# A change to a kernel

A Trainium2 kernel in Tile. Each change is traced through the code before it is run; then its result is given, and at the end why.

## The inputs

From the reference program:

~~~python
D_MODEL = 1024
BATCH = 1
SEQ = 512
DEPTH = 2
HEAD_DIM = 64
Q_BLOCK = 128
EPS = 1e-6
NEG_INF = -1e30
A_HEADS = 8
A_PATTERNS = ((128, 1), (512, 4), (2048, 16))
B_HEADS = 4
B_DK = 64
B_DV = 128
B_GATE_RANK = 16
B_GATE_TAU = 16.0
B_CHUNK = 64
C_HEADS = 8
C_KV_HEADS = 2
C_WINDOW = 128
D_HEADS = 8
D_Q_RANK = 384
D_KV_RANK = 256
D_NOPE = 64
D_ROPE = 32
D_V = 64
ROPE_BASE = 10000.0
D_FF = -(-8 * D_MODEL // (3 * 256)) * 256
L0_IN_SIZES = (A_HEADS * HEAD_DIM, A_HEADS * HEAD_DIM, A_HEADS * HEAD_DIM,
               B_HEADS * B_DK, B_HEADS * B_DK, B_HEADS * B_DV, B_HEADS * B_DV, B_GATE_RANK)
L0_IN = sum(L0_IN_SIZES)
L0_MIX = A_HEADS * HEAD_DIM + B_HEADS * B_DV
L1_IN_SIZES = (C_HEADS * HEAD_DIM, C_KV_HEADS * HEAD_DIM, C_KV_HEADS * HEAD_DIM,
               D_Q_RANK, D_KV_RANK, D_ROPE)
L1_IN = sum(L1_IN_SIZES)
L1_MIX = C_HEADS * HEAD_DIM + D_HEADS * D_V
N_EVEN = (DEPTH + 1) // 2
N_ODD = DEPTH // 2
GRID_W = 64
CTX_LEN = 256
N_MIXERS = 2
def setup_inputs(seed=0):
    out = dict(first_inputs(seed))
    for name, value in second_inputs(seed + 1).items():
        if name != "x":
            out[name + "_2"] = value
    return out
def setup_inputs(seed=0):
    import zlib
    import numpy as np
    out = dict(_drawn_inputs(seed))
    spreads = {}
    factors = {'norm_ffn_post': 3.097,
     'gla_norm': 3.304,
     'mla_q_norm': 8.0,
     'mla_kv_norm': 7.469,
     'ctx_2': 2.899,
     'c_ctx_2': 3.631,
     'norm1_g_2': 2.757,
     'norm2_g_2': 3.103,
     'ga_b_in_2': 8.0,
     'ga_ln_g_2': 8.0,
     'ga_ln_b_2': 8.0,
     'ga_b_s_2': 5.233,
     'ga_b_out_2': 8.0,
     'rw_w1_2': 8.0,
     'rw_w2_2': 8.0,
     'rw_a0_2': 3.274,
     'rw_a1_2': 6.447,
     'rw_a2_2': 6.36,
     'rw_k_k_2': 172.128,
     'rw_k_a_2': 2.945,
     'rw_ln_g_2': 6.78,
     'rw_ln_b_2': 62.059,
     'moe_b_grp_2': 8.0,
     'moe_b_exp_2': 8.0,
     'swa_sinks': 24.155}
    for name, (base, spread) in spreads.items():
        noise = np.random.default_rng([zlib.crc32(name.encode()), seed]).standard_normal(out[name].shape)
        drawn = base * np.exp(spread * noise) if base else spread * noise
        out[name] = jnp.asarray(drawn.astype(out[name].dtype))
    for name, factor in factors.items():
        out[name] = (out[name] * factor).astype(out[name].dtype)
    return out
~~~

## The kernel

This version passes the check below. Parts that the changes do not touch are left out, as marked.

~~~python
import math
from contextlib import ExitStack
import numpy as np
import concourse.bacc as bacc
import concourse.bass as bass
import concourse.tile as tile
from concourse import bass_utils, mybir
F32 = mybir.dt.float32
F32R = mybir.dt.float32r
I32 = mybir.dt.int32
U32 = mybir.dt.uint32
AF = mybir.ActivationFunctionType
OP = mybir.AluOpType
AX = mybir.AxisListType
PSUM = bass.MemoryType.PSUM
DRAM = bass.MemoryType.DRAM
P = 128
D = 1024
KD = D // P
T = 512
NT = T // P
CT = 256
TA = T + CT
# ... lines 24 to 42 left out
def consts():
# ... lines 44 to 68 left out
    cs, sn = np.cos(ang), np.sin(ang)
# ... lines 70 to 89 left out
    rs = np.ones((P, 1024))
# ... lines 91 to 98 left out
    bs = np.zeros((P, D))
# ... lines 100 to 102 left out
    sp, tp = np.arange(P)[:, None] % 64, np.arange(64)[None, :]
# ... lines 104 to 143 left out
class Kern:
    def __init__(self, nc, tc, ctx, io):
        self.nc, self.tc, self.ctx, self.io = nc, tc, ctx, io
# ... lines 147 to 149 left out
    def pool(self, name, bufs=1, space=None, ctx=None, side=None):
# ... lines 151 to 175 left out
        self.bias = {}
# ... lines 177 to 180 left out
    def carr(self, name):
        a, b = self.ccols[name]
        return self.io["cst"][:, a:b]
    def pvc(self, name, i=0, n=1):
        a = self.pcols[name] + i
        return self.pv[:, a : a + n]
# ... lines 187 to 189 left out
    def wload(self, src, nk, cols, pre=None):
# ... lines 191 to 193 left out
        L = self.wp.tile([P, 8, 256], F32R, tag="wL", name="wL", bufs=2)
# ... lines 195 to 226 left out
    def gemm_n(self, w, c0, c1, x, evac, ntile, tag="mm"):
        K = w.shape[0]
# ... lines 229 to 244 left out
        pp = self.pp.tile([P, 512], F32, tag="tp", name="sqp")
# ... lines 246 to 255 left out
        ms = self.pp.tile([P, 512], F32, tag="tp", name="msp")
# ... lines 257 to 282 left out
                ps = self.pp.tile([P, 512], F32, tag="tp", name="tps")
# ... lines 284 to 303 left out
            ps = self.pp.tile([P, 512], F32, tag="tp", name="ptps")
# ... lines 305 to 314 left out
    def attn_head(self, score, tables, scale, init, ranges, sink, v_of, out):
# ... lines 316 to 336 left out
        for kb, a, b, pt, i in self.head_pv(plist, v_of, out, ranges):
# ... lines 338 to 340 left out
            else:
                for q in range(a // P, b // P):
                    st = list(ranges(q))[0] == kb
# ... lines 344 to 375 left out
    def ffn(self, l):
        nc, io = self.nc, self.io
        nf = FF // P
        with ExitStack() as c:
            gp = self.pool(f"ffn{l}", ctx=c)
            g = gp.tile([P, nf, T], F32, name="ffng")
            with ExitStack() as c2:
                hp = self.pool(f"hffn{l}", ctx=c2)
# ... lines 384 to 403 left out
    def gemm_k(self, w, g, evac, pool, evac_c=None):
# ... lines 405 to 407 left out
        for half in range(2):
# ... lines 409 to 411 left out
            for k in range(nk):
# ... lines 413 to 418 left out
                for j in range(4):
                    lh, ll = WH[:, k % 4, j * P : (j + 1) * P], WL[:, k % 4, j * P : (j + 1) * P]
                    self.mm3(ps[j], lh, ll, gH[:, :T], gL[:, :T], k == 0, k == nk - 1)
                    if ntok > T:
                        o = pc[j // 2][:, (j % 2) * 256 : (j % 2) * 256 + 256]
                        st = k == 0 and j % 2 == 0
# ... lines 425 to 435 left out
        L = v(self.wp.tile([P, 8, 256], F32R, tag="wL", name="wL", bufs=2))
# ... lines 437 to 439 left out
    def mix_even(self, oT):
        nc, io = self.nc, self.io
        w = io["ab_w_in"]
        with ExitStack() as c:
# ... lines 444 to 448 left out
            G = gp.tile([P, NT, 512], F32, name="Gr")
            gl = gp.tile([16, T], F32, name="glow")
            with ExitStack() as c2:
# ... lines 452 to 455 left out
                hp = self.pool("hmix", ctx=c2)
# ... lines 457 to 500 left out
    def gla(self, qb, kb, vb, G, gl, oT):
        nc, io, wk = self.nc, self.io, self.wk
        with ExitStack() as c:
# ... lines 504 to 506 left out
            reset = ap.tile([P, 1024], F32, name="reset")
# ... lines 508 to 548 left out
                ps = self.pp.tile([P, 512], F32, tag="tp", name="k2ps")
# ... lines 550 to 552 left out
            S = ap.tile([P, 2, 8, P], F32, name="glaS")
            for n in range(7):
                for p in range(2):
                    ps = self.pp.tile([P, 512], F32, tag="tp", name="dsps")
# ... lines 557 to 623 left out
                ps = self.pp.tile([P, 512], F32, tag="tp", name="obps")
# ... lines 625 to 629 left out
    def mix_odd(self, oT):
        nc, io = self.nc, self.io
        w = io["cd_w_in"]
        with ExitStack() as c:
# ... lines 634 to 642 left out
            sp = self.pool("swaio", ctx=c1)
# ... lines 644 to 647 left out
            with ExitStack() as c2:
                hp = self.pool("hmix1", ctx=c2)
# ... lines 650 to 663 left out
                ps = self.pp.tile([P, 512], F32, tag="tp", name="cvps")
# ... lines 665 to 693 left out
    def mla(self, cq, ckv, kr, oT):
        nc, io, wk = self.nc, self.io, self.wk
        with ExitStack() as c:
# ... lines 697 to 715 left out
            ps = self.pp.tile([P, 512], F32, tag="tp", name="krps")
# ... lines 717 to 739 left out
            scale = 96.0 ** -0.5
# ... lines 741 to 761 left out
                sw = self.pp.tile([P, 512], F32, tag="tp", name="swps")
# ... lines 763 to 779 left out
    def ada_setup(self):
# ... lines 781 to 783 left out
        self.cs = mp.tile([P, KD, 32], F32, name="cs")
# ... lines 785 to 789 left out
    def ada(self, l, pool):
        nc = self.nc
        bias = self.pvc("ada_b_2", 48 * l, 48)
# ... lines 793 to 838 left out
    def gmlp(self):
        nc, io = self.nc, self.io
        NA = TA // P
        with ExitStack() as c:
            sp = self.pool("gmsmall", ctx=c)
            g1 = self.mod_gain(sp, 0, "norm1_g_2", 1, "g1")
            r = self.rstd_all(TA)
            rs = {}
            for i, a, b in self.spans(TA):
                rs[i] = sp.tile([P, b - a], F32, name=f"rs{i}")
# ... lines 849 to 853 left out
            with ExitStack() as c1:
                vp = self.pool("gmv", ctx=c1, side="right")
                v = vp.tile([P, NA, 2048], F32, name="gv")
                with ExitStack() as c2:
                    hp = self.pool("gmh1", ctx=c2)
# ... lines 859 to 871 left out
                tp = self.pool("gmt", ctx=c1, side="right")
                for t in range(NA):
                    st = tp.tile([P, 4, 6], F32, tag="bns", name="bns", bufs=2)
# ... lines 875 to 885 left out
                for q in range(4):
                    bs = tp.tile([P, 512], F32, tag="gbs", name="gbs", bufs=1)
# ... lines 888 to 899 left out
                            ps = self.pp.tile([P, 512], F32, tag="tp", name="gmps")
# ... lines 901 to 910 left out
            with ExitStack() as c2:
                hp = self.pool("gmh2", ctx=c2)
# ... lines 913 to 931 left out
    def moe(self, l, ntok, last):
        nc, io = self.nc, self.io
# ... lines 934 to 938 left out
        with ExitStack() as c:
            dp = self.pool(f"moedram{l}", space=DRAM, ctx=c)
# ... lines 941 to 944 left out
            sp = self.pool(f"moesmall{l}", ctx=c)
# ... lines 946 to 951 left out
            slots = sp.tile([1, 32], I32, name="slots")
# ... lines 953 to 998 left out
        nc, io = self.nc, self.io
# ... lines 1000 to 1017 left out
            ps = self.pp.tile([P, 512], F32, tag="tp", name="bxps")
# ... lines 1019 to 1036 left out
        ps = self.pp.tile([P, 512], F32, tag="tp", name="bhps")
# ... lines 1038 to 1055 left out
    def route(self, l, ntok, rp, hnat, tab, W, iA, iB, slots, ovt, caps, n128, n64):
        nc, io = self.nc, self.io
        V = nc.vector
# ... lines 1059 to 1102 left out
        def new(*shape, dt=F32):
# ... lines 1104 to 1120 left out
        ge, sg = new(nt, 4), new(nt)
        V.tensor_tensor(ge, gl, bcl(gm, 4), OP.subtract)
        nc.scalar.activation(ge, ge, AF.Exp)
        V.tensor_reduce(sg, ge, axis=AX.X, op=OP.add)
# ... lines 1125 to 1152 left out
        pre = new(nt + 1, 32)
# ... lines 1154 to 1223 left out
    def weighted(self, bp, ybuf, W, t, o):
        nc = self.nc
        y = bp.tile([P, 2, D], F32, tag="yy", name="yy", bufs=2)
        nc.sync.dma_start(y, ybuf[t * 2 * P : (t + 1) * 2 * P, :].rearrange("(p k) d -> p k d", k=2))
        nc.scalar.activation(o, y[:, 0, :], AF.Copy, scale=W[:, t, 0:1])
        nc.vector.scalar_tensor_tensor(o, y[:, 1, :], W[:, t, 1:2], o, OP.mult, OP.add)
    def combine(self, l, nt, bp, ybuf, W):
        nc = self.nc
        o = [bp.tile([P, D], F32, name=f"moeo{t}") for t in range(nt)]
        for t in range(nt):
            self.weighted(bp, ybuf, W, t, o[t])
        for d in range(KD):
            for i, a, b in self.spans(nt * P):
                ps = self.pp.tile([P, 512], F32, tag="tp", name="cops")
# ... lines 1238 to 1242 left out
    def final_prep(self, l, sp):
        nc = self.nc
        self.xn = sp.tile([P, NT, D], F32, name="xnat")
        for t in range(NT):
            for h in range(2):
                ps = self.pp.tile([P, 512], F32, tag="tp", name="fnps")
# ... lines 1249 to 1251 left out
        self.gbc = sp.tile([P, D], F32, name="gbc")
        for h in range(2):
            ps = self.pp.tile([P, 512], F32, tag="tp", name="gbps")
            for j in range(4):
                dg = sp.tile([P, P], F32, tag="dg", name="dg", bufs=2)
# ... lines 1257 to 1259 left out
        self.fg = sp.tile([P, D], F32, name="fg")
        nc.gpsimd.dma_start(self.fg, self.io["final_g"].to_broadcast((P, D)))
    def final(self, l, sp, bp, ybuf, W):
        nc = self.nc
        for t in range(NT):
            o = bp.tile([P, D], F32, tag="fo", name="fo", bufs=2)
# ... lines 1266 to 1269 left out
            jk = bp.tile([P, D], F32, tag="y", name="fjk", bufs=2)
            nc.scalar.activation(jk, o, AF.Square, accum_out=ss)
            nc.scalar.activation(ss, ss, AF.Sqrt, bias=self.bias["eps"], scale=1.0 / D)
            nc.vector.reciprocal(ss, ss)
            nc.vector.scalar_tensor_tensor(o, o, ss, self.fg, OP.mult, OP.mult)
            nc.sync.dma_start(self.io["out"][t * P : (t + 1) * P, :], o)
    def rwkv(self):
# ... lines 1277 to 1289 stand in the diff
            for n, t in R.items():
                self.dump(f"rw_{n}", t)
            self.xctx.close()
            with ExitStack() as c1:
                self.rwkv_scan(c1, R, dr)
            with ExitStack() as c1:
# ... lines 1296 to 1299 left out
                nc.sync.dma_start(self.xT.rearrange("p d t -> p (d t)"), dr["x"])
                for d in range(KD):
                    nc.sync.dma_start(y[:, d, :], dr["y"][d * P : (d + 1) * P, :])
# ... lines 1303 to 1308 left out
    def shift_sub(self, eng, xx, h, d0, d1, a, b, step, row):
# ... lines 1310 to 1313 left out
        if step < 0:
            eng.tensor_tensor(x4[:, :, :, s:], h4[:, :, :, : row - s], h4[:, :, :, s:], OP.subtract)
            edge = slice(0, s)
        else:
            eng.tensor_tensor(x4[:, :, :, : row - s], h4[:, :, :, s:], h4[:, :, :, : row - s], OP.subtract)
            edge = slice(row - s, row)
        eng.tensor_scalar(x4[:, :, :, edge], h4[:, :, :, edge], -1.0, None, OP.mult)
    def rwkv_project(self, c, R, dr):
        nc, io = self.nc, self.io
        hp = self.pool("rwh", ctx=c)
        self.wk = self.pool("rwwk", ctx=c)
# ... lines 1325 to 1330 stand in the diff
        r = self.rstd_all(TA)
        for d in range(KD):
            for i, a, b in self.spans(TA):
                t = self.wk.tile([P, 512], F32, tag="hn", name="hn", bufs=2)
                self.mod_h(t[:, : b - a], r, g1, 1, 0, d, i, a, b)
                nc.scalar.activation(h[:, d, a:b], t[:, : b - a], AF.Identity, bias=self.mod(1, 0, d, i))
# ... lines 1337 to 1340 left out
        nc.sync.dma_start(dr["x"], self.xT.rearrange("p d t -> p (d t)"))
        def mixed(j, ntok):
            out = []
            for d in range(KD):
                m = self.wk.tile([P, TA], F32, tag="mx", name="mx", bufs=2)
                nc.vector.scalar_tensor_tensor(
                    m[:, :ntok], xx[:, d, :ntok], self.pvc("rw_mu_2", 8 * j + d), h[:, d, :ntok], OP.mult, OP.add
                )
                H = hp.tile([P, TA], F32R, tag="mH", name="mH", bufs=9)
                L = hp.tile([P, TA], F32R, tag="mL", name="mL", bufs=9)
                self.split(H[:, :ntok], L[:, :ntok], m[:, :ntok])
                out.append((H, L))
            return out
        def weights(views, m):
            raw = hp.tile([P, KD, P], F32, tag="pw", name="pw", bufs=2)
            H = hp.tile([P, KD, P], F32R, tag="pH", name="pH", bufs=2)
            L = hp.tile([P, KD, P], F32R, tag="pL", name="pL", bufs=2)
# ... lines 1358 to 1361 left out
        def product(views, m, x, ntok):
            H, L = weights(views, m)
            out = []
            for t0 in range(0, ntok, T):
# ... lines 1366 to 1372 left out
                out.append((ps, t0, n))
            return out
        def full(j, w, name, ntok, extra=None):
            x = mixed(j, ntok)
            for f in range(KD):
                st = hp.tile([P, TA], F32, tag="st", name="st", bufs=3)
                for ps, t0, n in product([(0, w[:, f * P : (f + 1) * P])], P, x, ntok):
                    nc.scalar.activation(st[:, t0 : t0 + n], ps[:, :n], AF.Copy)
                nc.sync.dma_start(dr[name][f * P : (f + 1) * P, :], st[:, :ntok])
                if extra is not None:
                    extra(f, st)
        ss = self.pp.tile([P, 512], F32, tag="ss", name="ss")
        ss2 = self.pp.tile([P, 512], F32, tag="ss2", name="ss2")
        def squares(f, st):
            sq = self.wk.tile([P, TA], F32, tag="ksq", name="ksq", bufs=2)
            nc.scalar.activation(sq, st, AF.Square, scale=self.pvc("rw_k_k_2", f))
            for o, a, b in ((ss, 0, T), (ss2, T, TA)):
# ... lines 1390 to 1397 stand in the diff
        full(3, io["rw_wv"], "v", TA)
# ... lines 1399 to 1404 stand in the diff
        for a, b in ((0, 128), (128, 160)):
            ((ps, _, _),) = product([(0, io["rw_g1"][:, a:b])], b - a, x, T)
            sg = self.wk.tile([P, TA], F32, tag="ksq", name="rwsg", bufs=2)
            nc.scalar.activation(sg[: b - a, :T], ps[: b - a, :], AF.Sigmoid)
            raw = hp.tile([P, KD, P], F32, tag="pw", name="pw", bufs=2)
            wH = hp.tile([P, KD, P], F32R, tag="pH", name="pH", bufs=2)
            wL = hp.tile([P, KD, P], F32R, tag="pL", name="pL", bufs=2)
            nc.sync.dma_start(raw[: b - a], io["rw_g2"][a:b, :].rearrange("p (k f) -> p k f", f=P))
            gate.append((b - a, sg, raw, wH, wL))
        parts = []
        for n, sg, raw, wH, wL in gate:
            H = hp.tile([P, TA], F32R, tag="mH", name="mH", bufs=9)
            L = hp.tile([P, TA], F32R, tag="mL", name="mL", bufs=9)
            self.split(H[:n, :T], L[:n, :T], sg[:n, :T])
            self.split(wH[:n], wL[:n], raw[:n])
            parts.append((n, H, L, wH, wL))
        for f in range(KD):
            ps = self.pp.tile([P, 512], F32, tag="mm", name="mmps")
            for i, (n, H, L, wH, wL) in enumerate(parts):
                self.mm3(ps, wH[:n, f], wL[:n, f], H[:n, :T], L[:n, :T], i == 0, i == 1)
            st = hp.tile([P, TA], F32, tag="st", name="st", bufs=3)
            nc.scalar.activation(st[:, :T], ps, AF.Copy)
            nc.sync.dma_start(dr["g"][f * P : (f + 1) * P, :], st[:, :T])
    def rwkv_scan(self, c, R, dr):
        _RwkvScan(self, c, R, dr).run()
    def run(self):
# ... lines 1431 to 1435 left out
        with ExitStack() as cx:
# ... lines 1437 to 1440 left out
            with ExitStack() as c:
                self.wp = self.pool("wts2", ctx=c)
                self.wk = self.pool("work4", ctx=c)
                self.pp = _Tagged(self.pool("ps2", space=PSUM, ctx=c), {"mm": 4, "sc": 2, "tp": 2})
# ... lines 1445 to 1453 left out
class _RwkvScan:
    NSCAN = 36
    def __init__(self, K, c, R, dr):
        self.K, self.R, self.dr = K, R, dr
        self.nc, self.io = K.nc, K.io
        self.sp = K.pool("rws", ctx=c)
        self.dp = K.pool("rwsd", space=DRAM, ctx=c)
        self.pp = _Tagged(K.pool("rwps", space=PSUM, ctx=c), {"ry": 2, "u": 1, "s": 1, "aa": 2, "tp": 2})
        self.kap = math.exp(-0.5)
        self.cur = {}
    def t(self, shape, tag, bufs=1, dt=F32):
        return self.sp.tile([P, *shape], dt, tag=tag, name=tag, bufs=bufs)
    def ps(self, tag="tp"):
        return self.pp.tile([P, 512], F32, tag=tag, name=f"rw{tag}ps")
    def run(self):
        self.setup()
# ... lines 1470 to 1480 stand in the diff
            for i, _ in enumerate(self.scan(p)):
                goal = total * (i + 1) / self.NSCAN
                while done < goal:
                    w = next(fill, None)
                    if w is None:
                        break
                    done += w
# ... lines 1488 to 1510 stand in the diff
        self.mask = one("mask", 256)
        self.flip = one("flip", P)
        self.blk1 = one("blk1", P)
        self.reset = one("reset", 256)
        for t, n in ((self.mask, "rwmask"), (self.flip, "flip"), (self.blk1, "blk1")):
            nc.sync.dma_start(t, K.carr(n))
        nc.sync.dma_start(self.reset, K.carr("reset")[:, :256])
        self.wb = one("wb", 32)
        nc.vector.tensor_scalar(self.wb[:, :16], K.pvc("rw_w0_2", 0, 16), 0.5, None, OP.mult)
        nc.vector.tensor_scalar(self.wb[:, 16:], K.pvc("rw_a0_2", 0, 16), 0.5, None, OP.mult)
        self.ka = one("ka", 2, 8)
        nc.vector.tensor_scalar(self.ka[:, 0, :], K.pvc("rw_k_a_2", 0, 8), 0.5, None, OP.mult)
        nc.vector.tensor_scalar(self.ka[:, 1, :], K.pvc("rw_k_a_2", 0, 8), -0.5, 1.0, OP.mult, OP.add)
        x = K.xT.rearrange("p d t -> p (d t)")
        self.AAx = [x[:, i * 1536 : (i + 1) * 1536].rearrange("p (i t) -> p i t", t=64) for i in range(2)]
        self.Lt = x[:, 3072:4096].rearrange("p (s t) -> p s t", t=32)
        self.XTs = [one(f"XT{i}", 24, 64) for i in range(2)]
# ... lines 1528 to 1536 stand in the diff
    def base(self, u, z):
        return T if u == 0 else (256 * (u - 1) if z == 0 else 256 * (2 - u))
    def lane(self, t, u, z):
        a = self.base(u, z)
        v = t[:, a : a + 256].rearrange("p (j i) -> p j i", i=64)
        return v if z == 0 else v[:, ::-1, ::-1]
    def load_pre(self, p):
# ... lines 1544 to 1625 stand in the diff
                for z in range(2):
                    for j in range(4):
# ... lines 1628 to 1650 stand in the diff
            for q in range(2):
                r0 = 64 * (1 - q) + 32 * b
                nc.sync.dma_start(
                    d1[48 * b + 24 * q : 48 * b + 24 * q + 24].rearrange("i s t -> s i t"),
                    AAx[r0 : r0 + 32, :, 32 * b : 32 * b + 32],
                )
        nc.sync.dma_start(self.Lt[:96], d1)
    def subst(self, p):
        G, X, Lt = self.nc.gpsimd, self.X, self.Lt
        tmp = self.t([32, 32], "isub").rearrange("p s t -> p (s t)")
        G.memset(X[:96], 0.0)
        G.tensor_copy(X[:96].rearrange("p s t -> p (s t)")[:, 0::33], self.K.ones[:96, :32])
        yield 0
        for j in range(31, 0, -1):
            n = 32 - j
            o = tmp[:96, : j * n].rearrange("p (s t) -> p s t", t=n)
            G.tensor_tensor(
                o, Lt[:96, :j, j : j + 1].to_broadcast((96, j, n)),
                X[:96, j : j + 1, j:].to_broadcast((96, j, n)), OP.mult,
            )
            G.tensor_tensor(X[:96, :j, j:], X[:96, :j, j:], o, OP.add)
            yield 0
        Xo = self.cur[p]["Xo"] = self.t([32, 32], "isub")
        G.tensor_copy(Xo[:48], X[:48].rearrange("p s t -> p t s"))
        yield 0
    def back(self, p):
        nc = self.nc
        d2 = self.dp.tile([96, 32, 32], F32, tag="d2", name="rwd2", bufs=2)
        d3 = self.dp.tile([48, 32, 32], F32, tag="d3", name="rwd3", bufs=2)
        nc.sync.dma_start(d2, self.X[:96])
        nc.sync.dma_start(d3, self.cur[p].pop("Xo")[:48])
        XT = self.cur[p]["XT"] = self.XTs[p % 2]
        XoP = self.cur[p]["XoP"] = self.t([24, 32], "XoP")
        for q in range(2):
            r0 = 64 * (1 - q)
            nc.sync.dma_start(XoP[r0 : r0 + 32], d3[24 * q : 24 * q + 24].rearrange("i s t -> s i t"))
            for b in range(2):
                rows = slice(r0 + 32 * b, r0 + 32 * b + 32)
                nc.sync.dma_start(
                    XT[rows, :, 32 * b : 32 * b + 32],
                    d2[48 * b + 24 * q : 48 * b + 24 * q + 24].rearrange("i s t -> s i t"),
                )
    def merge(self, p):
        nc, L = self.nc, self.cur[p]
        A, PE = nc.scalar, nc.tensor
        XT, XoP, AAx = L["XT"], L.pop("XoP"), self.AAx[p % 2]
        for half in range(2):
            ps = self.ps()
            for i in range(12):
                for q in range(2):
                    r0 = 64 * (1 - q)
                    PE.matmul(
                        ps[r0 + 32 : r0 + 64, i * 32 : i * 32 + 32], AAx[r0 : r0 + 32, half * 12 + i, 32:],
                        XoP[r0 : r0 + 32, half * 12 + i, :], start=True, stop=True, skip_group_check=True,
                    )
                if i % 6 == 5:
                    yield 0.6
            for r1 in (32, 96):
                A.activation(
                    XoP[r1 : r1 + 32, half * 12 : half * 12 + 12].rearrange("p i t -> p (i t)"), ps[r1 : r1 + 32, :384], AF.Copy
                )
        for half in range(2):
            ps = self.ps()
            for i in range(12):
                for q in range(2):
                    r0 = 64 * (1 - q)
                    PE.matmul(
                        ps[r0 : r0 + 32, i * 32 : i * 32 + 32], XoP[r0 + 32 : r0 + 64, half * 12 + i, :],
                        XT[r0 + 32 : r0 + 64, half * 12 + i, 32:], start=True, stop=True, skip_group_check=True,
                    )
                if i % 6 == 5:
                    yield 0.6
            for q in range(2):
                r0 = 64 * (1 - q)
                A.activation(
                    XT[r0 : r0 + 32, half * 12 : half * 12 + 12, 32:],
                    ps[r0 : r0 + 32, :384].rearrange("p (i t) -> p i t", t=32), AF.Copy,
# ... lines 1728 to 1778 stand in the diff
            mk = (
                self.mask[:, :128].rearrange("p (q i) -> p q i", q=2).unsqueeze(1).to_broadcast((P, 2, 2, 64)),
                self.mask[:, 192:].unsqueeze(1).unsqueeze(1).to_broadcast((P, 2, 2, 64)),
            )
            for z in range(2):
                for h in range(2):
                    q = slice(64 * h, 64 * h + 64)
                    ps = self.ps("aa")
                    for j in range(4):
                        w = BK[q, 4 * z + j].rearrange("p s i -> p (s i)")
                        if lat:
                            PE.matmul(
                                ps[:, j * P : (j + 1) * P], w, AR[q, 4 * z + j].rearrange("p s i -> p (s i)"),
                                start=True, stop=True, skip_group_check=True,
                            )
                        else:
                            o = j * P + 64 * (1 - j % 2)
                            PE.matmul(ps[:, o : o + 64], w, AR[q, 4 * z + j, 0], start=True, stop=True, skip_group_check=True)
                    pv = ps.rearrange("p (m x i) -> p m x i", m=2, i=64)
                    V.tensor_tensor(AAk[:, 2 * z + h], pv[:, :, 1:3, :], mk[0], OP.mult)
# ... lines 1799 to 1805 stand in the diff
                    PE.transpose(ps[:, j * P : (j + 1) * P], BK[:, 4 * z + j].rearrange("p s i -> p (s i)"), K.ident)
# ... lines 1807 to 1813 stand in the diff
                src = v if z == 0 else vrev
                for m in range(2):
                    PE.transpose(ps[:, (2 * z + m) * P : (2 * z + m + 1) * P], src[:, a + m * P : a + (m + 1) * P], K.ident)
            p4 = ps.rearrange("p (z m f) -> p z m f", z=2, m=2)
            for i in range(2):
                A.activation(UV[:, :, i::2, :], p4, AF.Copy)
            L["UV"].append(UV)
            yield 0.45
            return AAk, UV
        def intra(u, AAk, UV):
            ps = self.ps()
            for z in range(2):
                for h in range(2):
                    for j in range(4):
                        m, pr = j // 2, j % 2
                        o = (2 * z + m) * P + 64 * h
                        PE.matmul(
                            ps[64 * (1 - pr) : 64 * (1 - pr) + 64, o : o + 64],
                            AAk[:, 2 * z + h, m, pr, :], UV[:, z, j, 64 * h : 64 * h + 64],
                            start=True, stop=True, skip_group_check=True,
                        )
                yield 0.85
# ... lines 1836 to 1860 stand in the diff
        XT = L["XT"]
        yn = L["yn"] = self.t([2, 2, 2, P], "yn")
        st = sp_ = None
        for u in range(3):
            AR, BKn, UV, AAr, Pc = (L[n][u] for n in ("AR", "BKn", "UV", "AAr", "P"))
            for j in range(4):
                m, q = j // 2, j % 2
                Vh = slice(64 * q, 64 * q + 64)
                Uh = slice(64 * (1 - q), 64 * (1 - q) + 64)
                last = u == 2 and j == 3
                rhs, rz = UV[Uh, :, j, :], self.rz[q]
                if st is not None:
                    ry = self.ps("ry")
                    for z in range(2):
                        if u:
                            PE.matmul(
                                ry[:, z * P : (z + 1) * P], AR[:, 4 * z + j].rearrange("p s i -> p (s i)"), st[:, z, :],
                                start=z == 0, stop=True, skip_group_check=True,
                            )
                        else:
                            PE.matmul(
                                ry[Uh, z * P : (z + 1) * P], AR[:, 4 * z + j, 0], st[:, z, :],
                                start=z == 0, stop=True, skip_group_check=True,
                            )
                    V.tensor_tensor(rz[Uh], ry[Uh, :256].rearrange("p (z f) -> p z f", z=2), rhs, OP.add)
                else:
                    V.tensor_copy(rz[Uh], rhs)
                yield 1
                up = self.ps("u")
                for z in range(2):
                    for h in range(2):
                        PE.matmul(
                            up[Uh, z * P + 64 * h : z * P + 64 * h + 64], XT[:, u * 8 + z * 4 + h * 2 + m, :],
                            rz[:, z, 64 * h : 64 * h + 64], start=True, stop=True, skip_group_check=True,
                        )
                A.activation(rhs, up[Uh, :256].rearrange("p (z f) -> p z f", z=2), AF.Copy)
                yield 1
                if not last:
                    for z in range(2):
                        for h in range(2):
                            PE.matmul(
                                self.sps[64 * h : 64 * h + 64, z * P + 64 * h : z * P + 64 * h + 64],
                                BKn[:, 4 * z + j, 64 * h : 64 * h + 64], UV[:, z, j, 64 * h : 64 * h + 64],
                                start=True, stop=True, skip_group_check=True,
                            )
                    new = self.t([2, P], "S")
                    for z in range(2):
                        pc = Pc[:, 4 * z + j : 4 * z + j + 1]
                        if st is None:
                            V.tensor_scalar(new[:, z], self.sps[:, z * P : (z + 1) * P], pc, None, OP.mult)
# ... lines 1911 to 1914 left out
                    st = new
# ... lines 1916 to 1930 left out
    def out(self, p):
        nc, K = self.nc, self.K
        V, A, PE = nc.vector, nc.scalar, nc.tensor
        L = self.cur.pop(p)
# ... lines 1935 to 1937 left out
        ps = self.ps()
# ... lines 1939 to 1943 left out
        bs = self.t([8, 6], "gbs")
        mv = self.t([8, 2], "gmv")
        rs = self.t([2, 8], "grs")
# ... lines 1947 to 1962 left out
        ps = self.ps()
# ... lines 1964 to 1966 left out
        A.activation(yT, ps, AF.Identity, scale=K.pvc("rw_ln_g_2", p), bias=K.pvc("rw_ln_b_2", p))
# ... lines 1968 to 1973 left out
        self.pool, self.bufs = pool, bufs
    def tile(self, shape, dt, tag, name):
        return self.pool.tile(shape, dt, tag=tag, name=name, bufs=self.bufs[tag])
# ... lines 1977 to 2019 left out
    io, feed = {"ccols": ccols}, {}
# ... lines 2021 to 2023 left out
        io[n] = nc.dram_tensor(f"in_{n}_dram", a.shape, mybir.dt.from_np(a.dtype), kind="ExternalInput").ap()
# ... lines 2025 to 2029 left out
~~~

## The check

Each version is built for the chip and then run in the instruction-level simulator with its race detector on. The run must end, and the outputs must be finite and agree with the reference within bounds. A version can fail by a data race, a semaphore race, a deadlock, NaN or inf, wrong values, a read of memory that it has not written, or a refusal by the build. The simulator fills memory that was never written with NaN and refuses most reads of bytes that still belong to an earlier tile. Tile gives a tile its slot at its first write; tiles of one tag take their slots in the order in which the code first writes them, while other ready work may be reordered; a deadlock over slots is found when the kernel is built.

## Change 1, to the kernel above

~~~diff
--- before.py
+++ after.py
@@ -1277,13 +1277,12 @@
         nc, io = self.nc, self.io
         with ExitStack() as c:
             dp = self.pool("rwdram", space=DRAM, ctx=c)
-            dr = {n: dp.tile([D, TA if n in "kv" else T], F32, name=f"rw_{n}") for n in ("r", "k", "v", "g", "y")}
+            dr = {n: dp.tile([D, TA if n in "kvq" else T], F32, name=f"rw_{n}") for n in ("r", "k", "v", "q", "g", "y")}
             dr["x"] = dp.tile([P, KD * T], F32, name="rw_x")
             sp = self.pool("rwsmall", ctx=c)
             R = {
                 "tw": sp.tile([P, TA], F32, name="rw_tw"),
                 "ah": sp.tile([P, TA], F32, name="rw_ah"),
-                "rs": sp.tile([16, TA], F32, name="rw_rs"),
             }
             with ExitStack() as c1:
                 self.rwkv_project(c1, R, dr)
@@ -1325,6 +1324,9 @@
         self.pp = _Tagged(self.pool("rwps1", space=PSUM, ctx=c), {"mm": 4, "ss": 1, "ss2": 1, "tp": 2})
         h = hp.tile([P, KD, TA], F32, name="rwhh")
         xx = hp.tile([P, KD, TA], F32, name="rwxx")
+        rs = hp.tile([16, TA], F32, name="rwrs")
+        bsel = hp.tile([16, D], F32, name="rwbsel")
+        nc.gpsimd.dma_start(bsel, self.carr("bsel")[:16, :])
         hsel = hp.tile([P, KD, 16], F32, name="rwhsel")
         nc.gpsimd.dma_start(hsel, self.carr("hsel").rearrange("p (d h) -> p d h", h=16))
         g1 = self.mod_gain(hp, 1, "norm1_g_2", 1, "rwg1")
@@ -1390,8 +1392,8 @@
                 nc.tensor.matmul(o[:16, : b - a], hsel[:, f, :], sq[:, a:b], start=f == 0, stop=f == KD - 1)
         full(2, io["rw_wk"], "k", TA, squares)
         for o, a, b in ((ss, 0, T), (ss2, T, TA)):
-            nc.scalar.activation(R["rs"][:, a:b], o[:16, : b - a], AF.Sqrt, bias=self.bias["kkeps"][:16, :])
-        nc.vector.reciprocal(R["rs"], R["rs"])
+            nc.scalar.activation(rs[:, a:b], o[:16, : b - a], AF.Sqrt, bias=self.bias["kkeps"][:16, :])
+        nc.vector.reciprocal(rs, rs)
         x = mixed(1, TA)
         for ps, t0, n in product([(0, io["rw_w1"][0]), (64, io["rw_w1"][1])], P, x, TA):
             nc.scalar.activation(R["tw"][:, t0 : t0 + n], ps[:, :n], AF.Tanh)
@@ -1399,6 +1401,16 @@
         x = mixed(4, TA)
         for ps, t0, n in product([(0, io["rw_a1"][0]), (64, io["rw_a1"][1])], P, x, TA):
             nc.scalar.activation(R["ah"][:, t0 : t0 + n], ps[:, :n], AF.Copy)
+        for f in range(KD):
+            st = hp.tile([P, TA], F32, tag="st", name="st", bufs=3)
+            nc.sync.dma_start(st, dr["k"][f * P : (f + 1) * P, :])
+            for a, b in ((0, T), (T, TA)):
+                ps = self.pp.tile([P, 512], F32, tag="tp", name="kkps")
+                nc.tensor.matmul(ps[:, : b - a], bsel[:, f * P : (f + 1) * P], rs[:, a:b], start=True, stop=True)
+                nc.vector.scalar_tensor_tensor(
+                    st[:, a:b], st[:, a:b], self.pvc("rw_k_k_2", f), ps[:, : b - a], OP.mult, OP.mult
+                )
+            nc.sync.dma_start(dr["q"][f * P : (f + 1) * P, :], st)
         full(0, io["rw_wr"], "r", T)
         x = mixed(5, T)
         gate = []
@@ -1470,11 +1482,13 @@
         drain = lambda *gs: sum(w for g in gs for w in g)
         for p in range(2):
             self.load_pre(p)
-            drain(self.pre(p), self.subst(p))
             if p == 0:
                 self.load_prep(0)
+            total = drain(self.pre(p))
+            if p == 0:
+                drain(self.subst(0))
                 self.back(0)
-        total = drain(self.prep(0)) + 14
+        total += drain(self.prep(0), self.merge(0)) + 4
         for p in range(8):
             fill = self.filler(p)
             done = 0
@@ -1488,23 +1502,28 @@
             drain(fill)
         drain(self.out(7))
     def filler(self, p):
+        if p + 1 < 8:
+            self.load_prep(p + 1)
         if p + 2 < 8:
             self.load_pre(p + 2)
-        if p + 1 < 8:
-            self.load_prep(p + 1)
         if p:
             yield from self.out(p - 1)
         if p + 1 < 8:
-            self.back(p + 1)
-        if p + 2 < 8:
-            yield from self.pre(p + 2)
-        if p + 1 < 8:
-            inv = self.subst(p + 2) if p + 2 < 8 else iter(())
+            inv = self.subst(p + 1)
             for w in self.prep(p + 1):
                 yield w
                 next(inv, None)
+                next(inv, None)
             for _ in inv:
                 pass
+            self.back(p + 1)
+            mrg = self.merge(p + 1)
+            if p + 2 < 8:
+                for i, w in enumerate(self.pre(p + 2)):
+                    yield w
+                    if i > 3:
+                        yield next(mrg, 0)
+            yield from mrg
     def setup(self):
         nc, K = self.nc, self.K
         one = lambda n, *s: self.sp.tile([P, *s], F32, name=f"rw{n}")
@@ -1528,9 +1547,9 @@
         for t in self.XTs:
             nc.gpsimd.memset(t, 0.0)
         self.X = one("X", 32, 32)
-        self.lora = [[one(f"lora{i}{n}", 2, P) for n in "wa"] for i in range(2)]
+        self.lora = [one(f"lora{n}", 2, P) for n in "wa"]
         self.rz = [one(f"rz{i}", 2, P) for i in range(2)]
-        for t in (*self.rz, *self.lora[0], *self.lora[1]):
+        for t in (*self.rz, *self.lora):
             nc.gpsimd.memset(t, 0.0)
         self.sps = self.ps("s")
         nc.vector.memset(self.sps, 0.0)
@@ -1544,82 +1563,85 @@
         nc = self.nc
         rows = slice(p * P, (p + 1) * P)
         L = self.cur[p] = {}
-        L["k"] = self.t([TA], "ink", 2)
-        nc.sync.dma_start(L["k"], self.dr["k"][rows, :])
-        for i, n in enumerate(("w2", "a2")):
-            L[n] = self.lora[p % 2][i]
+        for n, w in (("k", TA), ("q", TA), ("r", T)):
+            L[n] = self.t([w], f"in{n}")
+            nc.sync.dma_start(L[n], self.dr[n][rows, :])
+        for n, t in zip(("w2", "a2"), self.lora):
             for z in range(2):
                 q = slice(64 * z, 64 * z + 64)
-                nc.sync.dma_start(L[n][q, z, :], self.io[f"rw_{n}"][q, rows])
-        L["bs"] = self.sp.tile([16, P], F32, tag="inbs", name="inbs", bufs=1)
-        nc.sync.dma_start(L["bs"], self.K.carr("bsel")[:16, rows])
+                nc.sync.dma_start(t[q, z, :], self.io[f"rw_{n}"][q, rows])
     def load_prep(self, p):
-        nc = self.nc
-        rows = slice(p * P, (p + 1) * P)
-        for n, w in (("v", TA), ("r", T)):
-            self.cur[p][n] = self.t([w], f"in{n}")
-            nc.sync.dma_start(self.cur[p][n], self.dr[n][rows, :])
-    def decay(self, p, u, full):
-        nc, R, L = self.nc, self.R, self.cur[p]
-        V, A, PE = nc.vector, nc.scalar, nc.tensor
-        f2 = lambda t: t.rearrange("p j i -> p (j i)")
-        th = self.t([2, 2, 256], "th")
-        for z in range(2):
-            ps = self.ps()
-            a = self.base(u, z)
-            PE.matmul(ps[:, :256], L["w2"][:, z, :], R["tw"][:, a : a + 256], start=True, stop=True)
-            PE.matmul(ps[:, 256:], L["a2"][:, z, :], R["ah"][:, a : a + 256], start=True, stop=True)
-            for i in range(2):
-                o = th[:, i, z, :]
-                A.activation(
-                    o if z == 0 else o[:, ::-1], ps[:, i * 256 : i * 256 + 256], AF.Tanh,
-                    bias=self.wb[:, 16 * i + 8 * z + p : 16 * i + 8 * z + p + 1], scale=0.5,
-                )
-        thw = th[:, 0].rearrange("p z (j i) -> p z j i", i=64)
-        tha = th[:, 1].rearrange("p z (j i) -> p z j i", i=64)
-        sg = self.t([2, 4, 64], "sg")
-        cs = self.t([2, 4, 64], "cs")
-        E3 = self.t([2, 4, 64], "E3")
-        V.tensor_scalar(sg, thw, 0.5, 0.5, OP.mult, OP.add)
-        for z in range(2):
-            V.tensor_tensor_scan(f2(cs[:, z]), self.reset, f2(sg[:, z]), 0.0, OP.mult, OP.add)
-        V.tensor_tensor(sg, cs, sg, OP.subtract)
-        A.activation(E3, cs, AF.Exp, scale=self.kap)
-        A.activation(sg, sg, AF.Exp, scale=-self.kap)
-        if full:
-            A.activation(cs, cs, AF.Exp, scale=-self.kap)
-        return tha, sg, cs, E3
-    def removal(self, p, u, tha, E1, a_of):
-        V, kkn = self.nc.vector, self.cur[p]["kkn"]
-        bb = self.t([2, 4, 64], "bb")
-        for z in range(2):
-            o = a_of(z)
-            V.scalar_tensor_tensor(bb[:, z], tha[:, z], 1.0, self.lane(kkn, u, z), OP.add, OP.mult)
-            V.scalar_tensor_tensor(
-                o, self.lane(kkn, u, z).rearrange("p (m q) i -> p m q i", q=2), -1.0,
-                E1[:, z].rearrange("p (m q) i -> p m q i", q=2), OP.mult, OP.mult,
-            )
-        return bb
+        v = self.cur[p]["v"] = self.t([TA], "inv")
+        self.nc.sync.dma_start(v, self.dr["v"][p * P : (p + 1) * P, :])
     def pre(self, p):
         nc, K, R, L = self.nc, self.K, self.R, self.cur[p]
-        V, PE = nc.vector, nc.tensor
-        kkn = L["kkn"] = self.t([TA], "kkn", 2)
-        for a, b in ((0, T), (T, TA)):
-            ps = self.ps()
-            PE.matmul(ps[:, : b - a], L["bs"], R["rs"][:, a:b], start=True, stop=True)
-            V.scalar_tensor_tensor(kkn[:, a:b], L["k"][:, a:b], K.pvc("rw_k_k_2", p), ps[:, : b - a], OP.mult, OP.mult)
-        yield 1.3
+        V, A, G, PE = nc.vector, nc.scalar, nc.gpsimd, nc.tensor
+        for n in ("AR", "BK", "P"):
+            L[n] = []
+        k, kkn, r = L.pop("k"), L.pop("q"), L.pop("r")
         AAx = self.AAx[p % 2]
+        kms = L["kms"] = self.t([T], "kms", 2)
+        f2 = lambda t: t.rearrange("p j i -> p (j i)")
+        zm = lambda t: t.rearrange("p z (m q) i -> p (z m) q i", q=2)
+        mq = lambda t: t.rearrange("p (m q) i -> p m q i", q=2)
+        slot = lambda t: t.rearrange("p (x m q) s i -> p (x m) (q s) i", m=2, q=2)
         def elementwise(u):
-            tha, E1, _, E3 = self.decay(p, u, False)
-            AB = self.t([8, 2, 64], "BK", 2).rearrange("p (z m q) s i -> p s z m q i", z=2, m=2)
-            bb = self.removal(p, u, tha, E1, lambda z: AB[:, 0, z])
-            zm = lambda t: t.rearrange("p z (m q) i -> p (z m) q i", q=2)
-            V.scalar_tensor_tensor(
-                AB[:, 1].rearrange("p z m q i -> p (z m) q i"), zm(bb), 0.5, zm(E3), OP.mult, OP.mult
-            )
-            return AB
-        def products(u, AB):
+            lat = u > 0
+            th = self.t([2, 2, 256], "th")
+            for z in range(2):
+                ps = self.ps()
+                a = self.base(u, z)
+                PE.matmul(ps[:, :256], self.lora[0][:, z, :], R["tw"][:, a : a + 256], start=True, stop=True)
+                PE.matmul(ps[:, 256:], self.lora[1][:, z, :], R["ah"][:, a : a + 256], start=True, stop=True)
+                for i in range(2):
+                    o = th[:, i, z, :]
+                    A.activation(
+                        o if z == 0 else o[:, ::-1], ps[:, i * 256 : i * 256 + 256], AF.Tanh,
+                        bias=self.wb[:, 16 * i + 8 * z + p : 16 * i + 8 * z + p + 1], scale=0.5,
+                    )
+            thw = th[:, 0].rearrange("p z (j i) -> p z j i", i=64)
+            tha = th[:, 1].rearrange("p z (j i) -> p z j i", i=64)
+            sg = self.t([2, 4, 64], "sg")
+            cs = self.t([2, 4, 64], "cs")
+            E3 = self.t([2, 4, 64], "E3")
+            km = self.t([2, 4, 64], "km")
+            bb = self.t([2, 4, 64], "bb")
+            AR = self.t([8, 2 if lat else 1, 64], "ARl" if lat else "ARc", 6 if lat else 3)
+            BK = self.t([8, 2, 64], "BK", 3)
+            L["AR"].append(AR)
+            L["BK"].append(BK)
+            V.tensor_scalar(sg, thw, 0.5, 0.5, OP.mult, OP.add)
+            for z in range(2):
+                V.tensor_tensor_scan(f2(cs[:, z]), self.reset, f2(sg[:, z]), 0.0, OP.mult, OP.add)
+            V.tensor_tensor(sg, cs, sg, OP.subtract)
+            A.activation(km, tha, AF.Identity, scale=self.ka[:, 0, p : p + 1], bias=self.ka[:, 1, p : p + 1])
+            A.activation(E3, cs, AF.Exp, scale=self.kap)
+            A.activation(sg, sg, AF.Exp, scale=-self.kap)
+            A.activation(cs, cs, AF.Exp, scale=-self.kap)
+            Pc = self.t([8], f"P{u}", 3)
+            A.activation(Pc, cs.rearrange("p z j i -> p (z j) i")[:, :, 63], AF.Copy)
+            L["P"].append(Pc)
+            for z in range(2):
+                V.scalar_tensor_tensor(bb[:, z], tha[:, z], 1.0, self.lane(kkn, u, z), OP.add, OP.mult)
+                V.tensor_tensor(km[:, z], km[:, z], self.lane(k, u, z), OP.mult)
+            V.scalar_tensor_tensor(slot(BK)[:, :, 1:3, :], zm(bb), 0.5, zm(E3), OP.mult, OP.mult)
+            for z in range(2):
+                o = AR[:, 4 * z : 4 * z + 4]
+                o = slot(o)[:, :, 1:3, :] if lat else o.rearrange("p (m q) s i -> p m (q s) i", q=2)
+                V.scalar_tensor_tensor(o, mq(self.lane(kkn, u, z)), -1.0, mq(sg[:, z]), OP.mult, OP.mult)
+                if lat:
+                    V.tensor_tensor(
+                        slot(AR[:, 4 * z : 4 * z + 4])[:, :, 0::3, :], mq(self.lane(r, u, z)), mq(cs[:, z]), OP.mult
+                    )
+            V.tensor_tensor(slot(BK)[:, :, 0::3, :], zm(km), zm(E3), OP.mult)
+            for z in range(2 if lat else 0):
+                o = self.lane(kms, u, z)
+                if u == 1:
+                    G.tensor_copy(o, km[:, z])
+                else:
+                    G.tensor_tensor(o, o, km[:, z], OP.add)
+        def triangles(u):
+            AR, BK = L["AR"][u], L["BK"][u]
             for h in range(2):
                 q = slice(64 * h, 64 * h + 64)
                 ps = self.ps("aa")
@@ -1628,23 +1650,22 @@
                         m, pr = j // 2, j % 2
                         o = (2 * z + m) * 64
                         PE.matmul(
-                            ps[64 * (1 - pr) : 64 * (1 - pr) + 64, o : o + 64], AB[q, 1, z, m, pr, :], AB[q, 0, z, m, pr, :],
-                            start=True, stop=True, skip_group_check=True,
+                            ps[64 * (1 - pr) : 64 * (1 - pr) + 64, o : o + 64], BK[q, 4 * z + j, 1 - pr, :],
+                            AR[q, 4 * z + j, (1 - pr) if u else 0, :], start=True, stop=True, skip_group_check=True,
                         )
                 V.tensor_tensor(
                     AAx[:, u * 8 : u * 8 + 8].rearrange("p (z h m) t -> p z h m t", z=2, h=2)[:, :, h],
                     ps[:, :256].rearrange("p (z m t) -> p z m t", z=2, m=2),
                     self.mask[:, 128:192].unsqueeze(1).unsqueeze(1).to_broadcast((P, 2, 2, 64)), OP.mult,
                 )
-        last = None
         for u in range(3):
-            AB = elementwise(u)
+            elementwise(u)
             yield 0.9
-            if last is not None:
-                products(u - 1, last)
+            if u:
+                triangles(u - 1)
                 yield 1.7
-            last = AB
-        products(2, last)
+        V.scalar_tensor_tensor(kms, r, K.pvc("rw_r_k_2", p), kms, OP.mult, OP.mult)
+        triangles(2)
         yield 1.7
         d1 = self.dp.tile([96, 32, 32], F32, tag="d1", name="rwd1", bufs=2)
         for b in range(2):
@@ -1728,51 +1749,17 @@
                 )
     def prep(self, p):
         nc, K, L = self.nc, self.K, self.cur[p]
-        V, A, G, PE = nc.vector, nc.scalar, nc.gpsimd, nc.tensor
-        for n in ("AR", "BKn", "UV", "P"):
+        V, A, PE = nc.vector, nc.scalar, nc.tensor
+        for n in ("BKn", "UV"):
             L[n] = []
         L["AAr"] = [None]
-        k, v, r = L["k"], L["v"], L["r"]
+        v = L.pop("v")
         vrev = self.t([TA], "vrev")
         A.activation(vrev, v[:, ::-1], AF.Copy)
-        kms = self.t([T], "kms")
-        zm = lambda t: t.rearrange("p z (m q) i -> p (z m) q i", q=2)
-        slot = lambda t: t.rearrange("p (x m q) s i -> p (x m) (q s) i", m=2, q=2)
-        def elementwise(u):
+        def products(u):
             lat = u > 0
-            tha, E1, E2, E3 = self.decay(p, u, True)
-            Pc = self.t([8], f"P{u}", 2)
-            A.activation(Pc, E2.rearrange("p z j i -> p (z j) i")[:, :, 63], AF.Copy)
-            L["P"].append(Pc)
-            km = self.t([2, 4, 64], "km")
-            A.activation(km, tha, AF.Identity, scale=self.ka[:, 0, p : p + 1], bias=self.ka[:, 1, p : p + 1])
-            AR = self.t([8, 2 if lat else 1, 64], "ARl" if lat else "ARc", 4 if lat else 2)
-            BK = self.t([8, 2, 64], "BK", 2)
-            def a_of(z):
-                o = AR[:, 4 * z : 4 * z + 4]
-                return slot(o)[:, :, 1:3, :] if lat else o.rearrange("p (m q) s i -> p m (q s) i", q=2)
-            bb = self.removal(p, u, tha, E1, a_of)
-            for z in range(2):
-                V.tensor_tensor(km[:, z], km[:, z], self.lane(k, u, z), OP.mult)
-                if lat:
-                    V.tensor_tensor(
-                        slot(AR[:, 4 * z : 4 * z + 4])[:, :, 0::3, :],
-                        self.lane(r, u, z).rearrange("p (m q) i -> p m q i", q=2),
-                        E2[:, z].rearrange("p (m q) i -> p m q i", q=2), OP.mult,
-                    )
-            V.scalar_tensor_tensor(slot(BK)[:, :, 1:3, :], zm(bb), 0.5, zm(E3), OP.mult, OP.mult)
-            V.tensor_tensor(slot(BK)[:, :, 0::3, :], zm(km), zm(E3), OP.mult)
-            L["AR"].append(AR)
-            for z in range(2 if lat else 0):
-                o = self.lane(kms, u, z)
-                if u == 1:
-                    G.tensor_copy(o, km[:, z])
-                else:
-                    G.tensor_tensor(o, o, km[:, z], OP.add)
-            return AR, BK
-        def products(u, AR, BK):
-            lat = u > 0
-            AAk = self.t([4, 2, 2, 64], "AAk")
+            AR, BK = L["AR"][u], L["BK"][u]
+            AAk = self.t([4, 2, 2, 64], "AAk", 2)
             AAr = self.t([4, 2, 2, 64], "AAr", 4) if lat else None
             if lat:
                 L["AAr"].append(AAr)
@@ -1799,7 +1786,7 @@
                     if lat:
                         V.tensor_tensor(AAr[:, 2 * z + h], pv[:, :, 0::3, :], mk[1], OP.mult)
                     yield 0.85
-            BKn = self.t([8, P], "BKn", 6)
+            BKn = self.t([8, P], "BKn", 5)
             for z in range(2):
                 ps = self.ps()
                 for j in range(4):
@@ -1807,7 +1794,7 @@
                 A.activation(BKn[:, 4 * z : 4 * z + 4].rearrange("p j f -> p (j f)"), ps, AF.Copy)
             L["BKn"].append(BKn)
             yield 0.85
-            UV = self.t([2, 4, P], "UV", 6)
+            UV = self.t([2, 4, P], "UV", 5)
             ps = self.ps()
             for z in range(2):
                 a = self.base(u, 0) if z == 0 else 256 * u
@@ -1836,25 +1823,19 @@
             p4 = ps.rearrange("p (z m f) -> p z m f", z=2, m=2)
             A.activation(UV[64:, :, 0::2, :], p4[64:], AF.Copy)
             A.activation(UV[:64, :, 1::2, :], p4[:64], AF.Copy)
-        X = elementwise(0)
-        yield 0.85
+        last = None
         for u in range(3):
-            nxt = None
-            if u < 2:
-                nxt = elementwise(u + 1)
-                yield 0.85
-            pair = yield from products(u, *X)
-            if u == 1:
-                yield from self.merge(p)
-            yield from intra(u, *pair)
-            X = nxt
-        pr_ = self.t([2, 4, 64], "sg").rearrange("p z j i -> p (z j i)")
-        V.scalar_tensor_tensor(pr_, r, K.pvc("rw_r_k_2", p), kms, OP.mult, OP.mult)
+            new = yield from products(u)
+            if last is not None:
+                yield from intra(u - 1, *last)
+            last = new
         ps = self.ps()
-        PE.matmul(ps, self.blk1, pr_, start=True, stop=True)
+        PE.matmul(ps, self.blk1, L.pop("kms"), start=True, stop=True)
         bv = L["bv"] = self.t([T], "bv", 2)
         V.tensor_tensor(bv, ps, v[:, :T], OP.mult)
         yield 0.85
+        yield from intra(2, *last)
+        del L["BK"]
     def scan(self, p):
         nc, L = self.nc, self.cur[p]
         V, A, PE = nc.vector, nc.scalar, nc.tensor
~~~

### Trace

1. Hunks in diff order.
   - `rwkv`: adds DRAM tile `rw_q` [1024, 768]; drops the SBUF tile `rw_rs`.
   - `rwkv_project` head: adds `rs` [16, 768] and `bsel` [16, 1024] in pool `rwh`; `bsel` is loaded from constants.
   - After `full(2,...)`: the square root and reciprocal now go into the local `rs`.
   - After the `ah` block: an 8-trip loop loads `k`, does two matmuls (PSUM tag `tp`), scales in place and stores to `dr["q"]`.
   - `run`: new order, pre(0), subst(0), back(0), pre(1), then prep(0) and merge(0).
   - `filler`: order becomes loads, out(p-1), prep(p+1) with subst(p+1), back, then pre(p+2) with merge(p+1).
   - `setup`: one pair of `lora` tiles in place of two.
   - `load_pre`/`load_prep`: `ink`, `inq`, `inr` with one slot each; `v` alone in `load_prep`.
   - `pre`: now makes AR (`ARl` 6, `ARc` 3), BK (3), P (3), `kms` (2).
   - `prep`: reads AR and BK from `L`; `AAk` 2, `BKn` 5, `UV` 5; `kms` is used in the `bv` matmul; `del L["BK"]` at the end.

2. The DRAM names. `n in "kvq"` is true for k, v and q, so these have 768 columns; r, g and y keep 512. `dr["q"]` is written for f = 0..7, rows 0..1023, before `load_pre` reads `self.dr["q"][rows, :]` at width TA. Both run through Tile-tracked tiles, so the write is ordered before the read. This closes.

3. The new loop in project. `bsel` is written by the DMA from `self.carr("bsel")[:16, :]`, the array formerly sliced for `inbs`. `rs` gets columns 0..511 from `ss` and 512..767 from `ss2`, then the reciprocal. Matmul operands have 16 partitions starting at 0; the output is at most 512 fp32, one bank. The `scalar_tensor_tensor` takes `st` from SBUF and `ps` from PSUM. The Trainium skill's page on PSUM allows one PSUM tensor input per VectorE instruction, and a pointer scalar does not count. In and out are the same `st` elements. `st` has 3 slots; each tile is loaded, scaled, stored and dropped. This closes.

4. Are the slots of AR and BK consistent between writer and reader? With "p (x m q) s i -> p (x m) (q s) i", indices 1:3 are (q=0, s=1) and (q=1, s=0), so `a` and `b` sit at s = 1-pr. `triangles` reads `BK[q, 4 * z + j, 1 - pr, :]` and `AR[..., (1 - pr) if u else 0, :]`: j=0 gives s=1, j=1 gives s=0, j=3 gives s=0. The 0::3 writes fill (0,0) and (1,1), which completes BK and latent AR. ARc has s of size 1 and is filled whole. Addresses agree.

5. `kms`. For u=1 GpSimd copies over all 256-wide lanes: z=0 base 0, z=1 base 256, together 0..511. For u=2, z=0 base is 256 and z=1 base 0, again all columns. So `kms` is fully written before the multiply by `r`. It lives until `prep`'s `PE.matmul(ps, self.blk1, L.pop("kms"), ...)`. With 2 slots and pairs 0 and 1 live during startup, it fits; `kms` of pair 2 comes in filler(0) after prep(1) and prep(0). This closes.

6. AR and P: ARl takes 2 per pair, 6 slots for three pairs; ARc 1 per pair, 3 slots; `P{u}` likewise 3. Scan(p), prepared p+1 and pre p+2 are three pairs. This closes.

7. BK: `BK = self.t([8, 2, 64], "BK", 3)`, three tiles per pair, so 3 slots hold one pair. Steady trip, filler(0): prep(1) has read BK of pair 1 before pre(2) writes BK of pair 2, so the three slots free in turn. Middle trip filler(3): prep(4), then pre(5), the same. Last pre, filler(5): prep(6) then pre(7), the same.

8. Does the startup order keep that? The lines give: p=0, `total = drain(self.pre(0))`, writing BK(0,0), BK(0,1), BK(0,2) into slots 0, 1, 2. Then subst(0) and back(0), neither of which touches BK. Then p=1, `drain(self.pre(1))`, which writes BK(1,0), a fourth tile. Only afterwards comes `total += drain(self.prep(0), self.merge(0)) + 4`. prep(0) starts `products(0)` with `AR, BK = L["AR"][u], L["BK"][u]` and uses BK(0,0) as matmul weights `w` and in `PE.transpose`. So when BK(1,0) asks for a slot, all three tiles of pair 0 still have readers later in the code.

9. Can that be met by reordering, with prep(0) hoisted ahead of the blocked pre(1)? A slot is released only after all accessors of its tile, so BK(1,0) needs prep(0)'s products(0) to end. The matmuls of products(0) write `ps = self.ps("aa")`. `triangles(0)` of pre(1) also takes `self.ps("aa")`, twice (h = 0, 1), and those come earlier in the code. Tiles of one tag are first written in code order, so prep(0)'s first `aa` tile waits for pre(1)'s `aa` tiles. Those are first written by matmuls whose weights are `BK[q, 4 * z + j, 1 - pr, :]` with BK = BK(1,0).

10. The cycle in full: BK(1,0) first write → waits for the release of BK(0,0) → waits for prep(0) products(0) matmuls → wait for their `aa` tile → follows pre(1) triangles(0..2) `aa` tiles → wait for BK(1,0). Does the second `aa` slot break it? No: two slots do not change the order of first writes within the tag, and pre(1) has six `aa` tiles ahead.

11. Could prep(0)'s transposes free a BK tile without `aa`? BK(0,0) has both matmul and transpose readers, and the matmuls alone hold it. BK(0,1) and BK(0,2) are likewise read by `aa` matmuls of later products. No slot of the tag frees by another path.

12. In the passing code BK had 2 slots and each BK tile was both written and consumed inside a single `pre` or `prep`, so nothing was held across them. The change stretches the lifetime from `pre` to `prep`, and startup is the one place with two pairs alive.

13. Remaining places. Single `lora`, `ink`, `inq` and `inr`: load_pre(1) follows pre(0)'s reads, and load_pre(p+2) follows pre(p+1); this closes. `XTs` and `AAx` alternate by p % 2; merge(p+1) reads `AAx[(p+1) % 2]` while pre(p+2) writes the other. UV and BKn at 5 leave two free slots beside scan(p); the third waits for scan(p)'s u=0, whose printed tags `ry`, `u`, `S` prep does not use. The space totals cannot be formed from the printed lines.

14. Ranking: the arithmetic and addressing hold as far as printed. The slot cycle on BK and `aa` between pre(1) and prep(0) follows from code order alone, on every schedule. It is met at build, when slots are assigned, so no simulated value is reached. The forecast is a deadlock over slots found by the build.

Verdict before the run: it deadlocks (chance of passing: 4 in 100).

### Result

The version deadlocked.

~~~text
DeadlockException: Deadlock detected!
Tile inv_19563 (needed by I-19564, InstDMACopy from kernel.py::1575) is waiting for a slot of tag 'inv' (without tag= or offset=, a tile's tag is its name) of pool 'rws' (bufs=1); all of that tag's slots are held by inv_18784.
Tile ink_19565 (needed by I-19566, InstDMACopy from kernel.py::1568) is waiting for a slot of tag 'ink' (without tag= or offset=, a tile's tag is its name) of pool 'rws' (bufs=1); all of that tag's slots are held by ink_19048.
Tile inq_19567 (needed by I-19568, InstDMACopy from kernel.py::1568) is waiting for a slot of tag 'inq' (without tag= or offset=, a tile's tag is its name) of pool 'rws' (bufs=1); all of that tag's slots are held by inq_19050.
Tile inr_19569 (needed by I-19570, InstDMACopy from kernel.py::1568) is waiting for a slot of tag 'inr' (without tag= or offset=, a tile's tag is its name) of pool 'rws' (bufs=1); all of that tag's slots are held by inr_19052.
Tile BK_19076 (needed by I-19091, InstTensorScalarPtr from kernel.py::1627) is waiting for a slot of tag 'BK' (without tag= or offset=, a tile's tag is its name) of pool 'rws' (bufs=3); all of that tag's slots are held by BK_18804, BK_18840, BK_18900.
Tile bb_19110 (needed by I-19123, InstTensorScalarPtr from kernel.py::1625) is waiting for a slot of tag 'bb' (without tag= or offset=, a tile's tag is its name) of pool 'rws' (bufs=1); all of that tag's slots are held by bb_19074.
Tile km_19109 (needed by I-19117, InstActivation from kernel.py::1617) is waiting for a slot of tag 'km' (without tag= or offset=, a tile's tag is its name) of pool 'rws' (bufs=1); all of that tag's slots are held by km_19073.
Tile E3_19108 (needed by I-19118, InstActivation from kernel.py::1618) is waiting for a slot of tag 'E3' (without tag= or offset=, a tile's tag is its name) of pool 'rws' (bufs=1); all of that tag's slots are held by E3_19072.
[cut]
~~~

## Trying a fix

Steps 8 to 10 found this. `BK_19076` is the first BK of pair 1, and its holders `BK_18804`, `BK_18840` and `BK_18900` are the three of pair 0. `inv_18784` waits for the same `prep(0)`; the `bb`, `km`, `E3`, `ink`, `inq` and `inr` entries queue behind `pre(1)`. The message is cut.

~~~diff
--- before.py
+++ after.py
@@ -1481,13 +1481,11 @@
         self.setup()
         drain = lambda *gs: sum(w for g in gs for w in g)
-        for p in range(2):
-            self.load_pre(p)
-            if p == 0:
-                self.load_prep(0)
-            total = drain(self.pre(p))
-            if p == 0:
-                drain(self.subst(0))
-                self.back(0)
-        total += drain(self.prep(0), self.merge(0)) + 4
+        self.load_pre(0)
+        self.load_prep(0)
+        drain(self.pre(0), self.subst(0))
+        self.back(0)
+        self.load_pre(1)
+        total = drain(self.prep(0))
+        total += drain(self.pre(1), self.merge(0)) + 4
         for p in range(8):
             fill = self.filler(p)
~~~

With `prep(0)` before `pre(1)`, every reader of pair 0's BK precedes the fourth BK tile, as in `filler`; three slots suffice and `total` sums the same work. `merge(0)` reads `AAx[0]` while `pre(1)` writes `AAx[1]`, and `subst(0)` has read `Lt` before `pre(1)` refills it. The remaining risks are the five-slot UV and BKn tags beside `scan`, whose lines are partly left out, and the unprinted space totals. Neither adds a visible cycle, so passing is likely. Chance of passing: 85 in 100.

The patched version passed the check.

The run confirms that the startup order was the fault and that the five-slot UV and BKn tags and the space totals hold; it was not run on a chip. The forecast guessed at left-out `scan` lines for UV and BKn. The patch cures the fault and keeps all slot counts. It gives up the early place of `pre(1)`, so that startup follows the order of `filler`. In the cause, "`inv_18784` waits" is loose wording: it is the holder, and its release waits. No other printed place needs mending.

## Why change 1 failed

The deciding rule is Tile's: a slot frees only after all accessors of its tile, and tiles of one tag are first written in code order. The message confirms the BK wait; the `aa` link that closes the cycle is from the code. Before the change each BK tile was written and read inside one generator, so the startup order held no BK tile across `pre` and `prep`.

On a chip. The build stops while the instructions are being ordered, so no program exists and nothing reaches a chip.

The trace in hindsight. The forecast was right, by the real cause. Steps 8 to 10 decided it.

Step 12's words "nothing was held across them" hold for BK only. In the old code `ink` and `kkn`, with two slots each, were used in `pre` and read again in `prep`. Its words "startup is the one place with two pairs alive" are true of BK, but not of AR and P, which stay alive for up to three pairs in the steady trips, as step 6 counts.

Step 13's claims on UV, BKn and the single-slot inputs are borne out by the patched version, which keeps those counts. Its UV argument rested partly on left-out `scan` lines.

To carry over. When a change makes a tile live from one generator to a later one, count the tag's slots against every order in which the drivers call them, startup included, and check whether the freeing readers queue behind the blocked writer in another tag.
